# A change to a kernel

A Trainium2 kernel in raw Bass for eight cores. Each change is traced through the code before it is run; then its result is given, and at the end why.

## The inputs

From the reference program:

~~~python
D_MODEL = 1024
BATCH = 8
SEQ = 2048
DEPTH = 1
ATTN_HEADS = 8
QK_NOPE_DIM = 64
QK_ROPE_DIM = 32
QK_HEAD_DIM = QK_NOPE_DIM + QK_ROPE_DIM
V_HEAD_DIM = 64
Q_LORA_RANK = D_MODEL // 4
KV_LORA_RANK = D_MODEL // 8
ROPE_THETA = 10000.0
Q_BLOCK = 128
ATTN_WIDTH = ATTN_HEADS * V_HEAD_DIM
SSM_HEADS = 8
SSM_HEAD_DIM = 64
SSM_INNER = SSM_HEADS * SSM_HEAD_DIM
SSM_GROUPS = 2
SSM_STATE = 128
SSM_CONV = 5
SSM_CHUNK = 128
SSM_CONV_CH = SSM_INNER + 2 * SSM_GROUPS * SSM_STATE
D_MIX = ATTN_WIDTH + SSM_INNER
D_FF = 4 * D_MODEL
EPS = 1e-6
IN_SPLITS = (Q_LORA_RANK, KV_LORA_RANK, QK_ROPE_DIM, SSM_INNER, SSM_CONV_CH, 2 * SSM_HEADS)
IN_WIDTH = Q_LORA_RANK + KV_LORA_RANK + QK_ROPE_DIM + SSM_INNER + SSM_CONV_CH + 2 * SSM_HEADS
def setup_inputs(seed: int = 0) -> dict:
    key = jax.random.key(seed)
    ks = jax.random.split(key, 24)
    f32 = jnp.float32
    def nrm(k, shape, fan_in):
        return jax.random.normal(k, shape, f32) * (fan_in ** -0.5)
    def gain(k, shape):
        return 1.0 + 0.02 * jax.random.normal(k, shape, f32)
    x = jax.random.normal(ks[0], (BATCH, SEQ, D_MODEL), f32)
    positions = (jnp.arange(SEQ, dtype=jnp.int32)[None, :]
                 + jax.random.randint(ks[1], (BATCH, 1), 0, 4096, dtype=jnp.int32))
    a_log_fwd = jnp.log(jax.random.uniform(ks[13], (DEPTH, SSM_HEADS), f32, 1.0, 16.0))
    a_log_bwd = jnp.log(jax.random.uniform(ks[14], (DEPTH, SSM_HEADS), f32, 1.0, 16.0))
    def dt_bias(k):
        dt = jnp.exp(jax.random.uniform(k, (DEPTH, SSM_HEADS), f32, np.log(1e-3), np.log(1e-1)))
        return dt + jnp.log(-jnp.expm1(-dt))
    return {
        'x': x,
        'positions': positions,
        'ln_mix_g': gain(ks[2], (DEPTH, D_MODEL)),
        'w_in': nrm(ks[3], (DEPTH, D_MODEL, IN_WIDTH), D_MODEL),
        'q_a_norm_g': gain(ks[4], (DEPTH, Q_LORA_RANK)),
        'w_uq': nrm(ks[5], (DEPTH, Q_LORA_RANK, ATTN_HEADS * QK_HEAD_DIM), Q_LORA_RANK),
        'kv_a_norm_g': gain(ks[6], (DEPTH, KV_LORA_RANK)),
        'w_ukv': nrm(ks[7], (DEPTH, KV_LORA_RANK, ATTN_HEADS * (QK_NOPE_DIM + V_HEAD_DIM)), KV_LORA_RANK),
        'q_norm_g': gain(ks[8], (DEPTH, QK_HEAD_DIM)),
        'k_norm_g': gain(ks[9], (DEPTH, QK_HEAD_DIM)),
        'attn_out_norm_g': gain(ks[10], (DEPTH, ATTN_WIDTH)),
        'conv_w': nrm(ks[11], (DEPTH, SSM_CONV, 1, SSM_CONV_CH), SSM_CONV),
        'conv_b': 0.02 * jax.random.normal(ks[12], (DEPTH, SSM_CONV_CH), f32),
        'a_log_fwd': a_log_fwd,
        'a_log_bwd': a_log_bwd,
        'dt_bias_fwd': dt_bias(ks[15]),
        'dt_bias_bwd': dt_bias(ks[16]),
        'd_skip': gain(ks[17], (DEPTH, SSM_HEADS)),
        'ssm_norm_g': gain(ks[18], (DEPTH, SSM_INNER)),
        'w_out': nrm(ks[19], (DEPTH, D_MIX, D_MODEL), D_MIX),
        'ln_mlp_g': gain(ks[20], (DEPTH, D_MODEL)),
        'w_mlp_up': nrm(ks[21], (DEPTH, D_MODEL, D_FF), D_MODEL),
        'w_mlp_down': nrm(ks[22], (DEPTH, D_FF, D_MODEL), D_FF),
    }
~~~

## The kernel

This version passes the check below. Parts that the changes do not touch are left out, as marked.

~~~python
import math
from contextlib import ExitStack
import numpy as np
import concourse.bass as bass
import concourse.mybir as mybir
from concourse.bass_utils import run_bass_kernel_spmd
F32 = mybir.dt.float32
BF16 = mybir.dt.bfloat16
I32 = mybir.dt.int32
AF = mybir.ActivationFunctionType
ALU = mybir.AluOpType
AX = mybir.AxisListType
S = 2048
D = 1024
NT = 16
EPS = 1e-6
IN_W = 1968
C_LNMIX, C_LNMLP, C_QA, C_KVA, C_GK, C_GQ, C_GATT, C_GSSM, C_CONVB, C_CONVW, NCOL = 0, 8, 16, 18, 19, 20, 21, 29, 33, 41, 81
# ... lines 19 to 24 left out
def build_nc():
    nc = bass.Bass("TRN2", target_bir_lowering=False)
    x_d = nc.dram_tensor("x", [S, D], F32, kind="ExternalInput").ap()
    pos_d = nc.dram_tensor("pos", [128, NT], I32, kind="ExternalInput").ap()
    pcol_d = nc.dram_tensor("pcol", [128, NCOL], F32, kind="ExternalInput").ap()
    pbc_d = nc.dram_tensor("pbc", [128, NBC], F32, kind="ExternalInput").ap()
    cb_d = nc.dram_tensor("cb", [2, D], F32, kind="ExternalInput").ap()
    w_in_d = nc.dram_tensor("w_in", [D, IN_W], F32, kind="ExternalInput").ap()
    w_uq_d = nc.dram_tensor("w_uq", [256, 768], F32, kind="ExternalInput").ap()
    w_ukv_d = nc.dram_tensor("w_ukv", [128, 1024], F32, kind="ExternalInput").ap()
    w_out_d = nc.dram_tensor("w_out", [D, D], F32, kind="ExternalInput").ap()
# ... lines 36 to 41 stand in the diff
        sb = lambda name, shape, dt=F32: es.enter_context(nc.sbuf_tensor("s_" + name, shape, dt))
        s_a, s_v, s_g = sem("a_own"), sem("v_own"), sem("g_own")
        own = {"a": 0, "v": 0, "g": 0}
        def a_then(ins):
# ... lines 46 to 56 left out
        def bc(ap, n, axis, shape):
            return ap.unsqueeze(axis).to_broadcast(shape)
        pcol = sb("pcol", [128, NCOL])
        pbc = sb("pbc", [128, NBC])
        posi = sb("posi", [128, NT], I32)
        ident_b = sb("ident_b", [128, 128], BF16)
# ... lines 63 to 66 left out
        hT = sb("hT", [128, 8, S], BF16)
        BIG = sb("BIG", [128, 2, NT, 512])
        BIGb = BIG[:].bitcast(BF16)
        KT128 = BIGb[:, 1].rearrange("p a b -> p (a b)").rearrange("p (h s) -> p h s", s=S)
        KT = KT128[0:96]
        ident_f = BIG[:, 0, 15, 0:128]
        cw2 = sb("cw2", [128, 5, 8])
        d_par, g_const = sem("d_par"), sem("g_const")
        Y.dma_start(out=pcol[:], in_=pcol_d).then_inc(d_par, 16)
        Y.dma_start(out=pbc[:], in_=pbc_d).then_inc(d_par, 16)
        Y.dma_start(out=posi[:], in_=pos_d).then_inc(d_par, 16)
        PAR = 48
        g_then(G.memset(ident_f, 1.0))
        g_then(G.affine_select(out=ident_f, in_=ident_f, pattern=[[1, 128]], compare_op=ALU.is_equal,
                               fill=0.0, base=0, channel_multiplier=-1))
        G.tensor_copy(ident_b[:], ident_f).then_inc(g_const, 1)
# ... lines 83 to 86 left out
        def tk(t):
            return slice(t * 128, (t + 1) * 128)
# ... lines 89 to 91 left out
            return BIGb[:, 0, c, 512 + i * 128:512 + (i + 1) * 128]
        def zact(c):
            return BIGb[:, 1, c, 0:512]
        def prevb(c):
# ... lines 96 to 102 stand in the diff
            sbp = lambda name, shape, dt=F32: ph.enter_context(nc.sbuf_tensor("s_" + name, shape, dt, side="right"))
            Vt = sbp("Vt", [128, NT, 8, 65], BF16)
            wB = sbp("wB", [128, 8, 1040], BF16)
            with ExitStack() as ph2:
                sb2 = lambda name, shape, dt=F32: ph2.enter_context(nc.sbuf_tensor("s_" + name, shape, dt))
                ps2 = lambda name, shape, dt=F32: ph2.enter_context(nc.psum_tensor("p_" + name, shape, dt))
                posf = sb2("posf", [128, NT])
                tab = lambda i, n: BIG[:, 0, i:i + n, :].rearrange("p a b -> p (a b)")
                kcn = lambda ap: ap.rearrange("p (k c n) -> p k c n", c=NT, n=16)
                ang, kk, r1, sincos, tq, tkk = kcn(tab(6, 1)), kcn(tab(7, 1)), kcn(tab(8, 1)), kcn(tab(9, 1)), kcn(tab(10, 2)), kcn(tab(12, 2))
                wA = sb2("wA", [128, 8, 416], BF16)
# ... lines 114 to 120 stand in the diff
                rx = sb2("rx", [128, NT])
                ctm = [sb2(f"ctm{i}", [128, 384], BF16) for i in range(2)]
                cT = [sb2(f"cT{i}", [128, 384], BF16) for i in range(2)]
                st = sb2("st", [128, NT, 9])
                scrb = sb2("scrb", [128, 416], BF16)
                kpe = sb2("kpe", [128, NT, 32])
                kpr = sb2("kpr", [128, NT, 32])
                ktmp = sb2("ktmp", [128, 4, 16])
                scrk = sb2("scrk", [128, 512], BF16)
                scrq = sb2("scrq", [128, 768], BF16)
                ssk = sb2("ssk", [128, NT, 8])
                ssq = sb2("ssq", [128, NT, 8])
                rqk = sb2("rqk", [128, NT, 2, 8])
                kk2 = sb2("kk2", [128, 8])
                gqk = sb2("gqk", [128, 1])
                qr = sb2("qr", [128, 8, 32])
                qtmp = sb2("qtmp", [128, 4, 8, 16])
                Qtm = [sb2(f"Qtm{i}", [128, 8, 96], BF16) for i in range(2)]
                Ktm = [sb2(f"Ktm{i}", [128, 8, 128], BF16) for i in range(2)]
                psA = ps2("psA", [128, 512])
                ps_t = ps2("ps_t", [128, 1024], BF16)
                psQ = ps2("psQ", [128, 1024])
# ... lines 143 to 148 stand in the diff
                a_inv, v_r, g_eq, a_rq, v_gqk = sem("a_inv"), sem("v_r"), sem("g_eq"), sem("a_rq"), sem("v_gqk")
                p_A, a_cc, v_sums, v_kpe, g_kpr = sem("p_A"), sem("a_cc"), sem("v_sums"), sem("v_kpe"), sem("g_kpr")
                p_cT, a_cT, p_Q, p_K, p_V = sem("p_cT"), sem("a_cT"), sem("p_Q"), sem("p_K"), sem("p_V")
                a_sk, a_sq, a_V, v_rk, v_rq, v_rqr = sem("a_sk"), sem("a_sq"), sem("a_V"), sem("v_rk"), sem("v_rq"), sem("v_rqr")
                v_qn, v_Kn, g_Kr, g_Qr, p_Qt, g_ones = sem("v_qn"), sem("v_Kn"), sem("g_Kr"), sem("g_Qr"), sem("p_Qt"), sem("g_ones")
# ... lines 154 to 160 stand in the diff
                            Y.wait_ge(g_Kr, t + 1)
                            Y.dma_start_transpose(out=KT128[:, :, tk(t)], in_=Ktm[t % 2][:].rearrange("p h d -> p (h d)")).then_inc(d_KT[t % 2], 16)
                        t = step
                        if 0 <= t < NT:
                            Y.wait_ge(g_xn, t + 1)
                            Y.wait_ge(a_xn, t + 1)
                            Y.dma_start_transpose(out=hT[:, :, tk(t)], in_=xn[t % 2][:]).then_inc(d_hT[t % 2], 16)
                        t = step + 3
                        if t < NT:
                            Y.dma_start(out=xt[t % 3][:], in_=x_d[tk(t), :]).then_inc(d_x[t % 3], 16)
                def pool_set():
                    for dc in range(8):
                        G.dma_start(out=wA[:, dc, :], in_=w_in_d[dc * 128:(dc + 1) * 128, 0:416]).then_inc(d_wA, 16)
                    G.dma_start(out=wuq[:], in_=w_uq_d.rearrange("(c p) n -> p c n", p=128)).then_inc(d_wq, 16)
                    G.dma_start(out=wukv[:], in_=w_ukv_d).then_inc(d_wq, 16)
                def dve_set():
                    V.wait_ge(d_par, PAR)
                    v_then(V.tensor_copy(posf[:], posi[:]))
                    v_then(V.tensor_tensor(ang[:, 0], bc(pbc[:, B_INVF:B_INVF + 16], NT, 1, [128, NT, 16]),
                                           bc(posf[:], 16, 2, [128, NT, 16]), ALU.mult))
                    v_then(V.tensor_scalar(ang[:, 1], ang[:, 0], math.pi / 2, None, ALU.add))
                    v_then(V.tensor_scalar(kk[:], ang[:], 1.0 / TWO_PI, MAGIC, ALU.mult, ALU.add))
                    v_then(V.tensor_scalar(kk[:], kk[:], MAGIC, None, ALU.subtract))
                    v_then(V.scalar_tensor_tensor(r1[:], kk[:], -C1, ang[:], ALU.mult, ALU.add))
                    v_then(V.scalar_tensor_tensor(r1[:], kk[:], -C2, r1[:], ALU.mult, ALU.add))
                    V.tensor_scalar(r1[:], r1[:], math.pi, -math.pi, ALU.min, ALU.max).then_inc(v_rope, 1)
                    V.wait_ge(d_wA, 128)
                    V.tensor_tensor(wA[:], wA[:], bc(pcol[:, C_LNMIX:C_LNMIX + 8], 416, 2, [128, 8, 416]), ALU.mult).then_inc(v_wA, 1)
                def dve_wq():
                    V.wait_ge(d_wq, 32)
                    V.tensor_tensor(wuq[:], wuq[:], bc(pcol[:, C_QA:C_QA + 2], 768, 2, [128, 2, 768]), ALU.mult).then_inc(v_wq, 1)
                    V.tensor_scalar(wukv[:], wukv[:], pcol[:, C_KVA:C_KVA + 1], None, ALU.mult).then_inc(v_wq, 1)
                def pe1():
                    T.wait_ge(g_const, CONST)
                    for step in range(NT + 7):
# ... lines 196 to 205 left out
                        if 0 <= t < NT:
# ... lines 207 to 212 left out
                            for (lo, hi) in ((0, 512), (512, 768)):
                                for c in range(2):
                                    ins = T.matmul(psQ[:, lo:hi], lhsT=c_[:, tk(c)], rhs=wuq[:, c, lo:hi], start=c == 0, stop=c == 1)
# ... lines 216 to 226 left out
                        if 0 <= t < NT:
# ... lines 228 to 232 left out
                            for dc in range(8):
                                ins = T.matmul(psA[:, 0:416], lhsT=hT[:, dc, tk(t)], rhs=wA[:, dc, :], start=dc == 0, stop=dc == 7)
                            ins.then_inc(p_A, 1)
                        t = step - 3
                        if 0 <= t < NT:
                            T.wait_ge(a_cc, t + 1)
                            if t > 0:
                                T.wait_ge(a_cT, t)
# ... lines 241 to 246 stand in the diff
                    A.wait_ge(g_const, CONST)
                    for step in range(NT + 7):
                        t = step - 5
                        if 0 <= t < NT:
# ... lines 251 to 254 left out
                        if 0 <= t < NT:
# ... lines 256 to 260 left out
                            A.activation(sq_scr[:], xt[t % 3][:], AF.Square, scale=D ** -0.5, accum_out=ssx[:, t:t + 1]).then_inc(a_ss, 1)
# ... lines 262 to 274 left out
                        if 0 <= t < NT:
# ... lines 276 to 278 left out
                            A.mul(xn[t % 2][:, XH:D], xt[t % 3][:, XH:D], rx[:, t:t + 1]).then_inc(a_xn, 1)
# ... lines 280 to 303 left out
                            A.wait_ge(p_cT, t + 1)
                            if t >= 2:
                                A.wait_ge(p_V, t - 1)
                            A.copy(cT[t % 2][:], ps_t[:, 0:384]).then_inc(a_cT, 1)
# ... lines 308 to 319 stand in the diff
                            V.reciprocal(rx[:, t:t + 1], rx[:, t:t + 1]).then_inc(v_rx, 1)
                        t = step - 4
                        if 0 <= t < NT:
                            V.wait_ge(a_sk, t + 1)
                            V.tensor_reduce(ssk[:, t, :], scrk[:].rearrange("p (h d) -> p h d", d=64), AX.X, ALU.add).then_inc(v_rk, 1)
                            V.wait_ge(a_sq, t + 1)
                            V.tensor_reduce(ssq[:, t, :], scrq[:].rearrange("p (h d) -> p h d", d=96), AX.X, ALU.add).then_inc(v_rq, 1)
                        t = step - 4
                        if 0 <= t < NT:
# ... lines 329 to 336 left out
                            V.tensor_tensor(Qtm[t % 2][:, :, 0:64], q3[:, :, 0:64], bc(rqk[:, t, 0, :], 64, 2, [128, 8, 64]), ALU.mult)
                            if t > 0:
                                V.wait_ge(g_Qr, t)
                            V.tensor_tensor(qr[:], q3[:, :, 64:96], bc(rqk[:, t, 0, :], 32, 2, [128, 8, 32]), ALU.mult).then_inc(v_qn, 1)
                            if t >= 2:
                                V.wait_ge(d_KT[t % 2], 16 * (t // 2))
                            V.tensor_tensor(Ktm[t % 2][:, :, 0:64], psK[:].rearrange("p (h d) -> p h d", d=64), bc(rqk[:, t, 1, :], 64, 2, [128, 8, 64]),
# ... lines 344 to 349 stand in the diff
                            if t > 0:
                                V.wait_ge(v_sums, t)
                            c_ = ctm[t % 2]
# ... lines 353 to 358 left out
                def pool1():
# ... lines 360 to 362 left out
                    for half in range(2):
                        for tab, col_ in ((tq, B_GQR), (tkk, B_GKR)):
                            g_ = pbc[:, col_ + 16 * half:col_ + 16 * half + 16]
                            G.tensor_tensor(tab[:, 2 * half:2 * half + 2].rearrange("p k c n -> p (k c) n"), sincos[:].rearrange("p k c n -> p (k c) n"),
                                            bc(g_, 2 * NT, 1, [128, 2 * NT, 16]), ALU.mult).then_inc(g_tq, 1)
                    for t in range(NT):
                        G.memset(Vt[:, t, :, 64:65], 1.0).then_inc(g_ones, 1)
# ... lines 370 to 379 stand in the diff
                            G.wait_ge(v_rqr, t + 1)
                            if t >= 2:
                                G.wait_ge(d_KT[t % 2], 16 * (t // 2))
# ... lines 383 to 385 left out
                            G.tensor_tensor(Ktm[t % 2][:, :, 64:96], bc(kpr[:, t, :], 8, 1, [128, 8, 32]), bc(kk2[:], 32, 2, [128, 8, 32]),
                                            ALU.mult).then_inc(g_Kr, 1)
                        t = step - 5
                        if 0 <= t < NT:
# ... lines 390 to 395 left out
                            G.tensor_tensor(qtmp[:, 0:2], bc(qr[:, :, 0:16], 2, 1, [128, 2, 8, 16]), bc(tq[:, 0:2, t, :], 8, 2, [128, 2, 8, 16]), ALU.mult)
                            g_then(G.tensor_tensor(qtmp[:, 2:4], bc(qr[:, :, 16:32], 2, 1, [128, 2, 8, 16]), bc(tq[:, 2:4, t, :], 8, 2, [128, 2, 8, 16]),
                                                   ALU.mult))
                            G.tensor_tensor(Qtm[t % 2][:, :, 64:80], qtmp[:, 1], qtmp[:, 2], ALU.subtract)
                            G.tensor_tensor(Qtm[t % 2][:, :, 80:96], qtmp[:, 3], qtmp[:, 0], ALU.add).then_inc(g_Qr, 1)
                        t = step - 4
                        if 0 <= t < NT:
# ... lines 403 to 407 left out
                            G.tensor_tensor(ktmp[:, 0:2, :], bc(kp[:, 0:16], 2, 1, [128, 2, 16]), tkk[:, 0:2, t, :], ALU.mult)
                            g_then(G.tensor_tensor(ktmp[:, 2:4, :], bc(kp[:, 16:32], 2, 1, [128, 2, 16]), tkk[:, 2:4, t, :], ALU.mult))
                            G.tensor_tensor(kpr[:, t, 0:16], ktmp[:, 1, :], ktmp[:, 2, :], ALU.subtract)
                            G.tensor_tensor(kpr[:, t, 16:32], ktmp[:, 3, :], ktmp[:, 0, :], ALU.add).then_inc(g_kpr, 1)
                        t = step - 3
                        if 0 <= t < NT:
                            S_ = st[:, t, :]
                            G.wait_ge(v_sums, t + 1)
                            g_then(G.tensor_scalar(S_[:, 4:5], S_[:, 1:2], EPS, None, ALU.add))
                            G.tensor_scalar(S_[:, 7:8], S_[:, 2:3], 96 * EPS, S_[:, 4:5], ALU.add, ALU.mult)
                            G.tensor_scalar(S_[:, 3:4], S_[:, 0:1], EPS, EPS * EPS, ALU.mult, ALU.add).then_inc(g_eq, 1)
                        t = step
                        if 0 <= t < NT:
# ... lines 421 to 423 left out
                            G.tensor_tensor(xn[t % 2][:, 0:XH], xt[t % 3][:, 0:XH], rx[:, t:t + 1].to_broadcast([128, XH]), ALU.mult).then_inc(g_xn, 1)
# ... lines 425 to 449 left out
            g_wz, v_si = sem("g_wz"), sem("v_si")
            g_set, a_dt, v_da, p_acs, v_acs, a_exp5, v_wsb, v_x3, p_x3, v_T3 = (sem("g_set"), sem("a_dt"), sem("v_da"), sem("p_acs"), sem("v_acs"),
                sem("a_exp5"), sem("v_wsb"), sem("v_x3"), sem("p_x3"), sem("v_T3"))
            with ExitStack() as ph3:
                sb3 = lambda name, shape, dt=F32: ph3.enter_context(nc.sbuf_tensor("s_" + name, shape, dt, side="right"))
                ps3 = lambda name, shape, dt=F32: ph3.enter_context(nc.psum_tensor("p_" + name, shape, dt))
# ... lines 456 to 459 left out
                psX = ps3("psX", [128, 512])
                psC = ps3("psC", [128, 512])
# ... lines 462 to 467 left out
                brow = sb3("brow", [2, D], BF16)
                raw = [TABb[:, 2080 * i:2080 * i + S + 4] for i in range(2)]
                dg = [TABb[:, 4160 + 640 * i:4800 + 640 * i].rearrange("p (k c) -> p k c", c=128) for i in range(2)]
                th = [TABb[:, 5440 + 512 * i:5952 + 512 * i] for i in range(2)]
                p_L, a_E, p_PV, v_att = sem("p_L"), sem("a_E"), sem("p_PV"), sem("v_att")
                v_ssa, g_rs, v_attn, p_m, v_gatt = sem("v_ssa"), sem("g_rs"), sem("v_attn"), sem("p_m"), sem("v_gatt")
# ... lines 474 to 490 stand in the diff
                def beside(step):
                    return PACE[step - OFF] if 0 <= step - OFF < len(PACE) else ("", 0, 0, 0)
                def at(step, first, every, n):
                    k, r = divmod(step - first, every)
                    return k if r == 0 and 0 <= k < n else None
                def split(i):
                    return i // 128, i // 16 % 8, i % 16
                def pe2():
# ... lines 499 to 503 left out
                    for step in range(STEPS):
                        if step < N_IT:
                            qc, h, kt = split(step)
                            if step >= NPL:
# ... lines 508 to 524 stand in the diff
                        if kind == "C":
                            pc = conv_ps(i, j)
                            if q == 0:
                                T.wait_ge(v_dt, 1)
                                if n == 0:
                                    T.wait_ge(v_brow, 2)
# ... lines 531 to 541 stand in the diff
                            if cc >= 4:
                                if q == 0:
                                    T.matmul(pc[:], lhsT=brow[:, tk(cc)], rhs=ones_b[0:2, 0:1].to_broadcast([2, 512]), start=True, stop=False)
                                else:
                                    ins = T.matmul(pc[:], lhsT=dg[i % 2][:, k, :], rhs=raw[i % 2][:, j * 512 + k:j * 512 + k + 512], start=False, stop=q == 5)
                            else:
                                if q == 0:
                                    T.matmul(pc[:].rearrange("p (t c) -> p t c", c=128), lhsT=ones_b[0:2, :], rhs=bc(brow[:, tk(cc)], 4, 1, [2, 4, 128]),
                                             start=True, stop=False, skip_group_check=True)
                                else:
                                    for tl in range(4):
                                        o = (4 * j + tl) * 128 + k
                                        ins = T.matmul(pc[:, tk(tl)], lhsT=raw[i % 2][:, o:o + 128], rhs=dg[i % 2][:, k, :], start=False, stop=q == 5,
                                                       skip_group_check=True)
                            if q == 5:
                                ins.then_inc(p_c, 1)
                        if step == PR + 8:
                            T.wait_ge(v_da, 1)
                            T.wait_ge(g_set, 4)
                            T.wait_ge(v_si, 32)
                            for d_ in range(2):
                                T.matmul(psX[:, tk(d_)], lhsT=Tm[:, d_, :], rhs=da[:, d_].rearrange("p c h -> p (c h)"), start=True, stop=True)
                            T.matmul(psC[:, 0:256], lhsT=ones_f[:], rhs=fl(da), start=True, stop=True).then_inc(p_acs, 1)
                        if step == PR + 22:
                            for k, ps in ((0, psX), (1, psC)):
                                T.wait_ge(v_x3, k + 1)
                                T.wait_ge(v_acs, 2)
                                for b in range(8):
                                    ins = T.transpose(ps[:].bitcast(BF16)[0:96, tk(b)], X3[k][:, b].rearrange("p n r -> p (n r)"), ident_b[:])
                                ins.then_inc(p_x3, 1)
                        i = step - 3
                        if 0 <= i < N_IT:
# ... lines 574 to 578 left out
                            for qt in range(4):
                                ins = T.matmul(ps_o[hh % 2][:, qt, 0:65], lhsT=PT[i % NPT][:, tk(qt)], rhs=Vt[:, kt, h, :],
# ... lines 581 to 583 left out
                        if n is not None and n % 32 < 2:
                            qc, half = divmod(n, 32)
# ... lines 586 to 588 left out
                            for q2 in range(2):
                                for j in range(4):
                                    ins = T.transpose(ps_m[:, q2, tk(j)], attn[:, 2 * half + q2, tk(j)], ident_b[:])
                            ins.then_inc(p_m, 1)
                def act2():
                    A.wait_ge(v_QT, NT)
                    for step in range(STEPS):
                        i = step - 1
                        if 0 <= i < N_IT:
                            A.wait_ge(p_L, i + 1)
                            if i >= NPT:
                                A.wait_ge(p_PV, i - NPT + 1)
                            A.activation(PT[i % NPT][:], ps_l[i % NPL][:], AF.Exp, scale=1.0).then_inc(a_E, 1)
                        if step == OFF + 24:
                            A.wait_ge(v_dt, 1)
                            a_then(A.activation(a_bc[:], pbc[:, B_ALOG:B_ALOG + 16], AF.Exp))
                            A.mul(a_bc[:], a_bc[:], -1.0)
                            A.activation(dtx[:], dtx[:], AF.Exp).then_inc(a_dt, 1)
                        if step == PR:
# ... lines 608 to 616 left out
                        kind, i, j, q = beside(step - 2)
                        if kind == "C" and q == 5:
                            n = 4 * i + j
                            A.wait_ge(p_c, n + 1)
                            if n >= 2:
                                A.wait_ge(v_si, n - 1)
                            A.activation(th[n % 2], conv_ps(i, j)[:], AF.Tanh).then_inc(a_th, 1)
                def dve_conv():
                    V.tensor_scalar(cw2[:].rearrange("p k c -> p (k c)"), pcol[:, C_CONVW:C_CONVW + 40], 0.5, None, ALU.mult).then_inc(v_brow, 1)
# ... lines 626 to 629 left out
                    V.scalar_tensor_tensor(brow[:], cbr, 0.5, cbh, ALU.mult, ALU.subtract).then_inc(v_brow, 1)
                def sp2():
                    Y.wait_ge(v_QT, NT)
                    Y.wait_ge(d_KT[0], 8 * NT)
# ... lines 634 to 647 stand in the diff
                    for step in range(STEPS):
                        if step == PR + 4:
                            V.wait_ge(a_dt, 2)
                            V.tensor_tensor(da, dtsb, a_bc[:].rearrange("p (d h) -> p d h", h=8).unsqueeze(2).to_broadcast([128, 2, NT, 8]),
                                            ALU.mult).then_inc(v_da, 1)
                        if step == PR + 10:
                            V.wait_ge(p_acs, 1)
                            V.tensor_copy(PREP[:, 1], psX[:, 0:256]).then_inc(v_acs, 1)
                            V.tensor_copy(tot5, psC[:, 0:256]).then_inc(v_acs, 1)
# ... lines 657 to 673 left out
                        if step == PR + 25:
                            for k, (ps, to) in enumerate(((psX, acsT3), (psC, neguT3))):
# ... lines 676 to 704 left out
                        if n is not None and n % 32 < 2:
                            qc, half = divmod(n, 32)
                            V.wait_ge(p_m, 2 * qc + half + 1)
                            V.wait_ge(v_gatt, 1)
                            for q2 in range(2):
                                ins = V.tensor_tensor(QT[:, qc, 0:4, tk(2 * half + q2)], ps_m[:, q2, :].rearrange("p (j k) -> p j k", k=128), gatt[:], ALU.mult)
                            ins.then_inc(v_mixE, 1)
                        kind, i, j, q = beside(step - 1)
                        if kind == "D" and i == NT - 1:
                            V.wait_ge(p_dt, 1)
# ... lines 715 to 722 stand in the diff
                                    V.wait_ge(p_c, 4 * (i - 1))
# ... lines 724 to 735 stand in the diff
                            else:
                                V.scalar_tensor_tensor(BIGb[:, 0, 4 * j:4 * j + 4, tk(cc)], th[n % 2].rearrange("p (t c) -> p t c", c=128), 1.0,
                                                       conv_ps(i, j)[:].rearrange("p (t c) -> p t c", c=128), ALU.add, ALU.mult).then_inc(v_si, 1)
                def pool2():
                    G.wait_ge(v_QT, NT)
                    G.wait_ge(d_KT[0], 8 * NT)
                    G.wait_ge(d_KT[1], 8 * NT)
# ... lines 743 to 747 left out
                    for i in range(2):
                        G.memset(raw[i][:, 0:2], 0.0)
                        G.memset(raw[i][:, S + 2:S + 4], 0.0).then_inc(g_pad, 1)
# ... lines 751 to 760 left out
                    g_then(G.tensor_tensor(ident3[:], ident_b[:, 0:32], ident_b[:, 32:64], ALU.add))
                    G.tensor_tensor(ident3[:], ident3[:], ident_b[:, 64:96], ALU.add).then_inc(g_set, 1)
                    for qc in range(4):
                        G.wait_ge(v_ssa, qc + 1)
                        g_then(G.tensor_scalar(ssa[:, 0, :], ssa[:, 0, :], EPS, None, ALU.add))
                        G.tensor_tensor(ssa[:, 1, :], ssa[:, 0, :], mhalf[:], ALU.pow).then_inc(g_rs, 1)
                        if qc == 1:
                            G.wait_ge(p_L, 256)
                            for dc in range(8):
                                G.dma_start(out=QT[:, dc // 4, 4 + dc % 4, :], in_=w_in_d[dc * 128:(dc + 1) * 128, 416:928]).then_inc(d_wz, 16)
                            G.wait_ge(d_wz, 128)
                            for dc in range(8):
                                wz_ = QT[:, dc // 4, 4 + dc % 4, :]
                                G.tensor_scalar(wz_, wz_, pcol[:, C_LNMIX + dc:C_LNMIX + dc + 1], None, ALU.mult).then_inc(g_wz, 1)
# ... lines 775 to 786 left out
        d_wo, v_wo = sem("d_wo"), sem("v_wo")
        d_wup, d_wdn = [sem("d_wup0"), sem("d_wup1")], [sem("d_wdn0"), sem("d_wdn1")]
        d_hT6, p_u, a_rl, g_act, p_dn, v_acc, d_out = [sem("d_hT6_0"), sem("d_hT6_1")], sem("p_u"), sem("a_rl"), sem("g_act"), sem("p_dn"), sem("v_acc"), sem("d_out")
        with ExitStack() as ps_all:
# ... lines 791 to 812 left out
            def gains_up(fg):
                sl = fg % 2
                V.wait_ge(d_wup[sl], (32, 16)[sl] * (fg // 2 + 1))
                for dc in range(8):
                    w = wup0(dc) if sl == 0 else wup1[:, dc, :]
                    V.tensor_scalar(w, w, pcol[:, C_LNMLP + dc:C_LNMLP + dc + 1], None, ALU.mult).then_inc(v_gup, 1)
# ... lines 819 to 828 left out
            with ExitStack() as ph5:
# ... lines 830 to 846 left out
                p_t4, a_tr, p_z, a_z, p_cb, a_cb = sem("p_t4"), sem("a_tr"), sem("p_z"), sem("a_z"), sem("p_cb"), sem("a_cb")
                g_xw, p_st, v_sm, v_st, a_pv = sem("g_xw"), sem("p_st"), sem("v_sm"), sem("v_st"), sem("a_pv")
                p_zz, a_e = [sem("p_zzf"), sem("p_zzb")], [sem("a_ef"), sem("a_eb")]
                v_M, g_xd, p_y, p_yo, v_t1, g_ts, v_u = [sem("v_M0"), sem("v_M1")], sem("g_xd"), sem("p_y"), sem("p_yo"), sem("v_t1"), sem("g_ts"), sem("v_u")
                g_yg, a_sq5, g_r5, a_yn, d_mix = sem("g_yg"), sem("a_sq5"), sem("g_r5"), sem("a_yn"), [sem("d_mix0"), sem("d_mix1")]
                d_x6, p_o, v_xa = [sem("d_x6_0"), sem("d_x6_1")], [sem("p_o0"), sem("p_o1")], [sem("v_xa0"), sem("v_xa1")]
                a_xs, g_xn6, v_e6, v_r6, v_gup = sem("a_xs"), sem("g_xn6"), sem("v_e6"), sem("v_r6"), sem("v_gup")
                NB = NT - 1
                def pool_xw(n):
# ... lines 856 to 858 left out
                    G.tensor_tensor(h8(xsw[n % 2][:]), h8(xs(c)), bc(wsb[:, d_, c, :], 64, 2, [128, 8, 64]), ALU.mult).then_inc(g_xw, 1)
# ... lines 860 to 870 left out
                def dve_sm(n):
# ... lines 872 to 877 left out
                    V.tensor_tensor(h8(state[n % 2][:]), h8(state[(n - 1) % 2][:]), bc(cdec[:, d_, c, :], 64, 2, [128, 8, 64]), ALU.mult).then_inc(v_sm, 1)
                def dve_sa(n):
# ... lines 880 to 885 left out
                    else:
                        V.wait_ge(v_sm, n if n < NB else n - 1)
                        V.tensor_tensor(state[n % 2][:], state[n % 2][:], ps[:], ALU.add).then_inc(v_st, 1)
# ... lines 889 to 924 left out
                def act_cb(n):
# ... lines 926 to 928 left out
                    A.copy(hT[:, g, q * 512:(q + 1) * 512], ps_z[g][:]).then_inc(a_cb, 1)
                ZST = 6
                def sp5():
                    Y.wait_ge(v_mixE, 8)
                    for step in range(NT + 6):
                        c = step - 3
                        if 0 <= c < NT:
                            Y.wait_ge(a_yn, c + 1)
                            if c >= 4:
                                Y.wait_ge(p_o[0], c - 3)
                                Y.wait_ge(p_o[1], c - 3)
                            Y.dma_start_transpose(out=mixs[c % 4][:], in_=ynb[c % 2]).then_inc(d_mix[c % 2], 16)
                        t = step - 5
                        if 0 <= t < NT:
                            Y.wait_ge(g_xn6, t + 1)
                            Y.dma_start_transpose(out=hT[:, :, tk(t)], in_=xn6[t % 2]).then_inc(d_hT6[t % 2], 16)
                        t = step - 3
                        if 0 <= t < NT:
                            if t >= 2:
                                Y.wait_ge(v_xa[0], t - 1)
                                Y.wait_ge(v_xa[1], t - 1)
                            Y.dma_start(out=xt6[t % 2][:], in_=x_d[tk(t), :]).then_inc(d_x6[t % 2], 16)
                def pe4():
                    T.wait_ge(a_E, N_IT)
                    T.wait_ge(v_si, 32)
# ... lines 954 to 1070 left out
                def act4():
# ... lines 1072 to 1111 left out
                    def XS(t):
# ... lines 1113 to 1120 left out
                        A.activation(sq6, BIG[:, :, t, :], AF.Square, scale=D ** -0.5, accum_out=ss6[:, t:t + 1]).then_inc(a_xs, 1)
# ... lines 1122 to 1140 left out
                def dve4():
# ... lines 1142 to 1147 left out
                    for j in range(4):
                        V.tensor_scalar(wo[:, 4 + j, :], wo[:, 4 + j, :], pcol[:, C_GSSM + j:C_GSSM + j + 1], None, ALU.mult).then_inc(v_wo, 1)
                    V.wait_ge(a_cb, 8)
                    def M(g, c):
# ... lines 1152 to 1157 left out
                        V.tensor_tensor(Mt[g][:], Et[g][:], bc(hT[:, g, tk(c)], 8, 1, [128, 8, 128]), ALU.mult).then_inc(v_M[g], 1)
                    def T1(g, c):
# ... lines 1160 to 1165 left out
                        V.tensor_tensor(t1[:, lo:hi, g * 256:(g + 1) * 256].rearrange("p d (h k) -> p d h k", k=64),
                                        ps_yo[:].rearrange("p (d h k) -> p d h k", d=2, k=64)[:, lo:hi],
                                        bc(eacs[:, lo:hi, c, g * 4:g * 4 + 4], 64, 3, [128, hi - lo, 4, 64]), ALU.mult).then_inc(v_t1, 1)
                    def U(c):
# ... lines 1170 to 1175 left out
                        V.tensor_tensor(yg[c % 2][:], t1s[:], ps_y[:], ALU.add).then_inc(v_u, 1)
                    def XA(half, t):
# ... lines 1178 to 1182 left out
                        V.tensor_tensor(BIG[:, half, t, :], xt6[t % 2][:, cs], ps_o6[half][:], ALU.add).then_inc(v_xa[half], 1)
# ... lines 1184 to 1198 left out
                    V.tensor_scalar(ss6[:], ss6[:], EPS, None, ALU.add).then_inc(v_e6, 1)
                    V.wait_ge(v_e6, 1)
                    V.reciprocal(ss6[:], ss6[:]).then_inc(v_r6, 1)
                def pool4():
# ... lines 1203 to 1231 left out
                    def TS(c):
# ... lines 1233 to 1241 left out
                        else:
                            G.tensor_tensor(t1s[:], t1[:, 0], t1[:, 1], ALU.add).then_inc(g_ts, 1)
                    def XD(c):
# ... lines 1245 to 1248 left out
                        G.tensor_tensor(h8(xsd[c % 2]), h8(xs(c)), bc(pbc[:, B_DSKIP:B_DSKIP + 8], 64, 2, [128, 8, 64]), ALU.mult).then_inc(g_xd, 1)
# ... lines 1250 to 1273 left out
            with ExitStack() as ph7:
# ... lines 1275 to 1332 left out
                def dve6():
                    for n in range(NFG * 32):
# ... lines 1335 to 1340 left out
                        V.scalar_tensor_tensor(BIG[:, half, t, :], psD[n % 4], ss6[:, t:t + 1], BIG[:, half, t, :], ALU.mult, ALU.add).then_inc(v_acc, 1)
                        if n % 32 == 23 and n // 32 + 1 < NFG:
                            gains_up(n // 32 + 1)
                def sp6():
                    for t in range(NT):
                        Y.wait_ge(v_acc, 32 * (NFG - 1) + 2 * (t + 1))
                        Y.dma_start(out=out_d[tk(t), :].rearrange("p (a b) -> p a b", b=512), in_=BIG[:, :, t, :]).then_inc(d_out, 16)
                    Y.wait_ge(d_out, 16 * NT)
# ... lines 1349 to 1356 left out
def _host_params(inp, b):
    f = np.float32
    pcol = np.zeros((128, NCOL), f)
# ... lines 1360 to 1388 left out
def kernel(**inputs):
# ... lines 1390 to 1394 left out
    for b in range(8):
        pcol, pbc, pos = _host_params(inp, b)
# ... lines 1397 to 1409 left out
~~~

## The check

Each version is built for the chip and then run in the instruction-level simulator with its race detector on. The run must end, and the outputs must be finite and agree with the reference within bounds. A version can fail by a data race, a semaphore race, a deadlock, NaN or inf, wrong values, a read of memory that it has not written, or a refusal by the build. The simulator fills memory that was never written with NaN and refuses most reads of bytes that still belong to an earlier tile. The race detector takes semaphore waits and drains, with what follows from them, as order. Queue order serves between TensorE's matmuls and transposes, except in the row-tile case below; on another engine it does not order a compute instruction's write after an earlier compute instruction's read, whatever the distance. It also counts as data races, when nothing orders them, two engines on one PSUM bank and 32-partition quadrant, reads included; two matmuls from different row tiles of one tiling mode into one bank and quadrant; and two Pool instructions in which different Q7 cores both read or both write the same 16 partitions, the cores being counted from each operand's start partition. A wait on an engine's compute instruction covers its earlier compute instructions. Most reads of SBUF or PSUM bytes last written under another tensor's name are refused, padding included.

## Change 1, to the kernel above

~~~diff
--- before.py
+++ after.py
@@ -36,6 +36,7 @@
     w_up_d = nc.dram_tensor("w_up", [D, 4096], F32, kind="ExternalInput").ap()
     w_dn_d = nc.dram_tensor("w_dn", [4096, D], F32, kind="ExternalInput").ap()
     out_d = nc.dram_tensor("out", [S, D], F32, kind="ExternalOutput").ap()
+    xraw_d = nc.dram_tensor("xraw", [4, 128, S], BF16, kind="Internal").ap()
     T, A, V, G, Y = nc.tensor, nc.scalar, nc.vector, nc.gpsimd, nc.sync
     with ExitStack() as es:
         sem = lambda name: es.enter_context(nc.semaphore(name))
@@ -96,7 +97,8 @@
             return BIGb[:, 1, c, 512:1024]
         def b_tm(g, c):
             return QT[:, 2 + c // 8, 4 + c % 8 // 2, c % 2 * 256 + g * 128:c % 2 * 256 + (g + 1) * 128]
-        d_wB, v_wB = sem("d_wB"), sem("v_wB")
+        d_wBx, d_wB, v_wBx, v_wB = sem("d_wBx"), sem("d_wB"), sem("v_wBx"), sem("v_wB")
+        p_x1, v_x1, d_xs = sem("p_x1"), sem("v_x1"), [sem("d_xs0"), sem("d_xs1")]
         v_QT, d_KT, v_mixE = sem("v_QT"), [sem("d_KT0"), sem("d_KT1")], sem("v_mixE")
         phS = ExitStack()
         with ExitStack() as ph:
@@ -114,7 +116,7 @@
                 wuq = sb2("wuq", [128, 2, 768], BF16)
                 wukv = sb2("wukv", [128, 1024], BF16)
                 xt = [tab(2 * i, 2) for i in range(3)]
-                XH = 512
+                XH = 768
                 xn = [sb2(f"xn{i}", [128, D], BF16) for i in range(2)]
                 sq_scr = sb2("sq_scr", [128, D], BF16)
                 ssx = sb2("ssx", [128, NT])
@@ -143,6 +145,8 @@
                 psK = ps2("psK", [128, 512])
                 psV = ps2("psV", [128, 512])
                 ps_t2 = ps2("ps_t2", [128, 1024], BF16)
+                ps_x1 = ps2("ps_x1", [128, 512])
+                xst = [sb2(f"xst{i}", [128, 512], BF16) for i in range(2)]
                 v_rope, a_rope, g_tq, v_wA, v_wq = sem("v_rope"), sem("a_rope"), sem("g_tq"), sem("v_wA"), sem("v_wq")
                 d_wA, d_wq, d_x = sem("d_wA"), sem("d_wq"), [sem(f"d_x{i}") for i in range(3)]
                 a_ss, a_rx, v_rx, g_xn, a_xn, a_c2, d_hT = sem("a_ss"), sem("a_rx"), sem("v_rx"), sem("g_xn"), sem("a_xn"), sem("a_c2"), [sem("d_hT0"), sem("d_hT1")]
@@ -154,7 +158,12 @@
                 def sp1():
                     for t in range(3):
                         Y.dma_start(out=xt[t % 3][:], in_=x_d[tk(t), :]).then_inc(d_x[t % 3], 16)
-                    for step in range(NT + 5):
+                    for step in range(NT + 8):
+                        n = step - 8
+                        if 0 <= n < 16:
+                            q, g = divmod(n, 4)
+                            Y.wait_ge(v_x1, n + 1)
+                            Y.dma_start(out=xraw_d[g, :, q * 512:(q + 1) * 512], in_=xst[n % 2][:]).then_inc(d_xs[n % 2], 16)
                         t = step - 5
                         if 0 <= t < NT:
                             Y.wait_ge(v_Kn, t + 1)
@@ -241,6 +250,15 @@
                             for c in range(3):
                                 ins = T.transpose(ps_t[:, tk(c)], ctm[t % 2][:, tk(c)], ident_b[:])
                             ins.then_inc(p_cT, 1)
+                        n = step - 7
+                        if 0 <= n < 16:
+                            q, g = divmod(n, 4)
+                            T.wait_ge(v_wBx, min(n, 3) + 1)
+                            if n > 0:
+                                T.wait_ge(v_x1, n)
+                            for dc in range(8):
+                                ins = T.matmul(ps_x1[:], lhsT=wB[:, dc, tk(g)], rhs=hT[:, dc, q * 512:(q + 1) * 512], start=dc == 0, stop=dc == 7)
+                            ins.then_inc(p_x1, 1)
                 def act1():
                     A.wait_ge(v_rope, 1)
                     A.activation(sincos[:], r1[:], AF.Sin).then_inc(a_rope, 1)
@@ -308,12 +326,18 @@
                 def dve1():
                     dve_set()
                     V.tensor_tensor(gqk[:], pcol[:, C_GQ:C_GQ + 1], pcol[:, C_GK:C_GK + 1], ALU.mult).then_inc(v_gqk, 1)
-                    for step in range(NT + 7):
+                    for step in range(NT + 8):
                         t = step - 6
                         if 0 <= t < NT:
                             V.wait_ge(p_Qt, t + 1)
                             V.wait_ge(v_gqk, 1)
                             V.tensor_scalar(QT[0:96, t // 4, :, tk(t % 4)], ps_t2[0:96, :].rearrange("p (h k) -> p h k", k=128), gqk[0:96, 0:1], None, ALU.mult).then_inc(v_QT, 1)
+                        n = step - 8
+                        if 0 <= n < 16:
+                            V.wait_ge(p_x1, n + 1)
+                            if n >= 2:
+                                V.wait_ge(d_xs[n % 2], 16 * (n // 2))
+                            V.tensor_copy(xst[n % 2][:], ps_x1[:]).then_inc(v_x1, 1)
                         t = step
                         if 0 <= t < NT:
                             V.wait_ge(a_rx, t + 1)
@@ -344,6 +368,10 @@
                                             ALU.mult).then_inc(v_Kn, 1)
                         if step == 0:
                             dve_wq()
+                        g = step - 4
+                        if 0 <= g < 4:
+                            V.wait_ge(d_wBx, 16)
+                            V.tensor_tensor(wB[:, :, tk(g)], wB[:, :, tk(g)], bc(pcol[:, C_LNMIX:C_LNMIX + 8], 128, 2, [128, 8, 128]), ALU.mult).then_inc(v_wBx, 1)
                         t = step - 2
                         if 0 <= t < NT:
                             V.wait_ge(a_cc, t + 1)
@@ -370,10 +398,10 @@
                     for i in range(2):
                         G.memset(Ktm[i][:, :, 96:128], 0.0).then_inc(g_ones, 1)
                     for step in range(NT + 7):
-                        if step == 4:
-                            for dc in range(8):
-                                G.dma_start(out=wB[:, dc, 0:1024], in_=w_in_d[dc * 128:(dc + 1) * 128, 928:1952]).then_inc(d_wB, 16)
-                            G.dma_start(out=wB[:, :, 1024:1040], in_=w_in_d[:, 1952:1968].rearrange("(c p) n -> p c n", p=128)).then_inc(d_wB, 16)
+                        if step == 1:
+                            G.dma_start(out=wB[:, :, 0:512], in_=w_in_d[:, 928:1440].rearrange("(c p) n -> p c n", p=128)).then_inc(d_wBx, 16)
+                        if step == 6:
+                            G.dma_start(out=wB[:, :, 512:1040], in_=w_in_d[:, 1440:1968].rearrange("(c p) n -> p c n", p=128)).then_inc(d_wB, 16)
                         t = step - 5
                         if 0 <= t < NT:
                             G.wait_ge(g_kpr, t + 1)
@@ -474,17 +502,20 @@
                 d_cb, g_m2, v_brow = sem("d_cb"), sem("g_m2"), sem("v_brow")
                 cbr, cbh = att[0:2, 0:2, :].rearrange("p a n -> p (a n)"), att[0:2, 2:4, :].rearrange("p a n -> p (a n)")
                 m2 = sb3("m2", [2, 1])
-                p_dt, v_dt, p_x, v_raw, v_dg, p_c, a_th = sem("p_dt"), sem("v_dt"), sem("p_x"), sem("v_raw"), sem("v_dg"), sem("p_c"), sem("a_th")
+                d_raw, p_dt, v_dt, p_x, v_raw, v_dg, p_c, a_th = sem("d_raw"), sem("p_dt"), sem("v_dt"), sem("p_x"), sem("v_raw"), sem("v_dg"), sem("p_c"), sem("a_th")
                 g_pad, d_wz = sem("g_pad"), sem("d_wz")
                 N_IT = 4 * 8 * NT
                 STEPS = N_IT + 32
-                CC = (4, 5, 6, 7, 0, 1, 2, 3)
+                CC = (4, 0, 5, 1, 6, 2, 7, 3)
                 OFF = 16
-                PACE = [("D", t, 0, 0) for t in range(NT)]
+                work = [("D", t, 0, 0) for t in range(NT)]
                 for i in range(9):
                     for j in range(4):
-                        PACE += [("X", i, j, q) for q in range(8)] if i < 8 else []
-                        PACE += [("C", i - 1, j, q) for q in range(6)] if i > 0 else []
+                        work += [("X", i, j, q) for q in range(8)] if i < 8 and i % 2 == 0 else []
+                        work += [("C", i - 1, j, q) for q in range(6)] if i > 0 else []
+                PACE = []
+                for w in range(0, len(work), 3):
+                    PACE += work[w:w + 3] + [("", 0, 0, 0)]
                 def conv_ps(i, j):
                     return psX if i == 7 and j % 2 == 1 else psC
                 PR = 484
@@ -508,17 +539,18 @@
                                 T.wait_ge(a_E, step - NPL + 1)
                             T.matmul(ps_l[step % NPL][:], lhsT=KT[:, h, tk(kt)], rhs=QT[0:96, qc, h, :], start=True, stop=True).then_inc(p_L, 1)
                         kind, i, j, q = beside(step)
-                        n, cc = 4 * i + j, CC[i % 8]
+                        n, nx, cc = 4 * i + j, 2 * i + j, CC[i % 8]
                         if kind == "D":
                             if i == 0:
                                 T.wait_ge(v_wB, 8)
+                                T.wait_ge(v_x1, 16)
                             for dc in range(8):
                                 ins = T.matmul(psC[:, 16 * i:16 * i + 16], lhsT=hT[:, dc, tk(i)], rhs=wB[:, dc, 1024:1040], start=dc == 0, stop=dc == 7)
                             if i == NT - 1:
                                 ins.then_inc(p_dt, 1)
                         if kind == "X":
-                            if q == 0 and n > 0:
-                                T.wait_ge(v_raw, n)
+                            if q == 0 and nx > 0:
+                                T.wait_ge(v_raw, nx)
                             ins = T.matmul(psX[:], lhsT=wB[:, q, tk(cc)], rhs=hT[:, q, j * 512:(j + 1) * 512], start=q == 0, stop=q == 7)
                             if q == 7:
                                 ins.then_inc(p_x, 1)
@@ -531,11 +563,14 @@
                                 elif i < 7 or j == 0:
                                     T.wait_ge(v_si, n)
                                 elif j == 1:
-                                    T.wait_ge(v_raw, 32)
+                                    T.wait_ge(v_raw, 16)
                                 else:
                                     T.wait_ge(v_si, n - 1)
                                 if j == 0:
-                                    T.wait_ge(v_raw, 4 * i + 4)
+                                    if i % 2 == 0:
+                                        T.wait_ge(v_raw, 2 * i + 4)
+                                    else:
+                                        T.wait_ge(d_raw, 16 * (i // 2 + 1))
                                     T.wait_ge(v_dg, i + 1)
                                     T.wait_ge(g_pad, 2)
                             k = q - 1
@@ -634,14 +669,20 @@
                     Y.wait_ge(d_KT[1], 8 * NT)
                     Y.wait_ge(a_V, NT)
                     Y.dma_start(out=cbr, in_=cb_d).then_inc(d_cb, 16)
+                    Y.wait_ge(d_xs[0], 128)
+                    Y.wait_ge(d_xs[1], 128)
+                    for i in range(1, 8, 2):
+                        if i >= 2:
+                            Y.wait_ge(p_c, 4 * (i - 1))
+                        Y.dma_start(out=raw[i % 2][:, 2:S + 2], in_=xraw_d[CC[i]]).then_inc(d_raw, 16)
                 def dve2():
                     V.wait_ge(d_KT[0], 8 * NT)
                     V.wait_ge(d_KT[1], 8 * NT)
                     V.wait_ge(a_V, NT)
                     V.wait_ge(g_Qr, NT)
-                    V.wait_ge(d_wB, 144)
+                    V.wait_ge(d_wB, 16)
                     for dc in range(8):
-                        V.tensor_scalar(wB[:, dc, :], wB[:, dc, :], pcol[:, C_LNMIX + dc:C_LNMIX + dc + 1], None, ALU.mult).then_inc(v_wB, 1)
+                        V.tensor_scalar(wB[:, dc, 512:1040], wB[:, dc, 512:1040], pcol[:, C_LNMIX + dc:C_LNMIX + dc + 1], None, ALU.mult).then_inc(v_wB, 1)
                     V.tensor_copy(gatt[:], bc(pcol[:, C_GATT:C_GATT + 4], 128, 2, [128, 4, 128])).then_inc(v_gatt, 1)
                     dve_conv()
                     V.wait_ge(v_brow, 2)
@@ -715,8 +756,7 @@
                             V.tensor_tensor(dtx[:], psC[:, 0:256].rearrange("p (t h) -> p t h", h=16), bc(pbc[:, B_DTB:B_DTB + 16], NT, 1, [128, NT, 16]),
                                             ALU.add).then_inc(v_dt, 1)
                         if kind == "X" and q == 7:
-                            n = 4 * i + j
-                            V.wait_ge(p_x, n + 1)
+                            V.wait_ge(p_x, 2 * i + j + 1)
                             if j == 0:
                                 V.wait_ge(g_pad, 2)
                                 if i >= 2:
@@ -724,12 +764,15 @@
                             V.tensor_copy(raw[i % 2][:, 2 + j * 512:2 + (j + 1) * 512], psX[:]).then_inc(v_raw, 1)
                             if j == 2:
                                 V.wait_ge(v_brow, 1)
-                                V.tensor_tensor(dg[i % 2], bc(ident_b[:], 5, 1, [128, 5, 128]), bc(cw2[:, :, CC[i]], 128, 2, [128, 5, 128]),
+                                V.tensor_tensor(dg[0], bc(ident_b[:], 5, 1, [128, 5, 128]), bc(cw2[:, :, CC[i]], 128, 2, [128, 5, 128]),
                                                 ALU.mult).then_inc(v_dg, 1)
                         kind, i, j, q = beside(step - 3)
                         if kind == "C" and q == 5:
                             n, cc = 4 * i + j, CC[i]
                             V.wait_ge(a_th, n + 1)
+                            if i % 2 == 0 and j == 1:
+                                V.tensor_tensor(dg[1], bc(ident_b[:], 5, 1, [128, 5, 128]), bc(cw2[:, :, CC[i + 1]], 128, 2, [128, 5, 128]),
+                                                ALU.mult).then_inc(v_dg, 1)
                             if cc >= 4:
                                 V.scalar_tensor_tensor(BIGb[:, 0, 4 * j:4 * j + 4, 512 + (cc - 4) * 128:512 + (cc - 3) * 128], th[n % 2].rearrange("p (t c) -> p t c", c=128), 1.0,
                                                        psC[:].rearrange("p (t c) -> p t c", c=128), ALU.add, ALU.mult).then_inc(v_si, 1)
~~~

### Trace

**Step 1. The diff, hunk by hunk.**
- `xraw_d`: new internal DRAM tensor [4,128,2048], BF16.
- Semaphores `d_wBx`, `v_wBx`, `p_x1`, `v_x1`, `d_xs[2]`.
- `XH` 512→768: Pool scales 768 columns of `xn`, ACT 256.
- `ps_x1` (one bank) and `xst[2]` (1 KiB each) added to phase 1.
- `sp1`: NT+8 steps; stores `xst` to `xraw_d`.
- `pe1`: matmul group n at step n+7 into `ps_x1`.
- `dve1`: copies `ps_x1` to `xst` at step n+8; scales `wB` 0:512 at steps 4 to 7.
- `pool1`: `wB` loaded as 0:512 (step 1) and 512:1040 (step 6).
- Phase 2: `CC` reordered, X only for even i, a blank after every three PACE items, `nx`, new `v_raw` counts, `d_raw`.
- `sp2`: waits on `d_xs`, loads odd `raw`.
- `dve2`: scales only 512:1040; `dg[1]` built at C, even i, j == 1.

**Step 2. Space.** PSUM in phase 1: psA 1, ps_t 1, psQ 2, psK 1, psV 1, ps_t2 1, ps_x1 1, so 8 banks, which fits. For SBUF, `hT` 32768, `BIG` 65536, `Vt` 16640 and `wB` 16640 are printed. If QT is 32768, as its indices suggest, the visible total is near 209,500 bytes of about 212,800 with `xst`. Lines 63 to 66 are left out, so the exact total cannot be formed; nothing printed shows an overflow.

**Step 3. wB.** The step 1 load casts F32 to BF16 on the Pool queue, and the Trainium skill's DMA page ties a cast to that path. `d_wBx` reaches 16 once and DVE waits for 16. Scaling g=0..3 raises `v_wBx` to 1..4; PE waits `min(n, 3) + 1`. The second load touches 512:1040 only, and `V.wait_ge(d_wB, 16)` matches its single DMA. Closed.

**Step 4. hT for the x matmul.** n=0 at step 7 reads tiles 0..3; n=4 at step 11 reads 4..7; n=15 at step 22 reads 12..15. Earlier in `pe1` the `psA` group reads the same tiles; its step offset and wait are left out, but DVE uses its sums at `step - 2`, so those tiles were waited on. Nothing printed contradicts the order.

**Step 5. ps_x1 and xst inside phase 1.** PE waits `v_x1` ≥ n before overwriting. DVE n=2 waits `d_xs[0]` ≥ 16, and n=15 waits `d_xs[1]` ≥ 112, that is, stores 1,3,…,13. Slot reuse is right. The last two stores, n=14 and n=15, are waited on by no line of `dve1`.

**Step 6. xraw and raw.** Each `d_xs` receives 8×16 = 128, and SP waits 128 on both, so the DRAM reads follow the writes. `d_raw` for i=1,3,5,7 is 16,32,48,64. The i=3 load waits `p_c` 8, which follows PE's wait for `d_raw` 16, so increments of two loads do not mix. Pads 0:2 and S+2:S+4 are disjoint from the load.

**Step 7. Conv counts.** Even i: `v_raw` 2i+4 = 4,8,12,16; `nx` = 2i+j; the i=7 wait of 16 agrees. `v_dg` goes 1 (X0 j2), 2 (C0 j1), 3 (X2 j2), 4 (C2 j1), in the order PE asks for. `dg[0]` for i=2 follows `p_c` 4, after all of C0. `dg[1]` for i=3 follows a tanh later than C1. Closed.

**Step 8. Length of PACE.** Work is 16 + 4·32 + 8·24 = 336 items, 448 with blanks, the last at step 462, before PR = 484. D ends at step 36, and ACT's `v_dt` wait is at step 40. Closed.

**Step 9. Can adjacent C groups lock PE against DVE?** With no X between them, C2 occupies work 128..151. C2 j0 q5 is work 133, PACE 177, step 193; j1 q0 is work 134, PACE 178, step 194. There PE waits `v_si` 9, which DVE gives at step 196. PE's PV for iteration 191, the last of a head, stands after that wait in step 194. If DVE waits for that head at its step 194, 195 or 196, ahead of the conv code, neither moves. That DVE line is left out (657 to 704), so this is a real danger but not proved. The same alignment recurs at step 210 (work 146).

**Step 10. Who frees xst for phase 2?** `xst` belongs to `ph2` and is the last printed left-side tile. `Vt` and `wB` hold the right 33,280 bytes, and `sb3` tiles (`side="right"`) are taken beneath them, growing down into the bytes that `ph2` gave up. By the estimate of step 2, `xst` ends about 3.3 KB under that edge, so an early `sb3` tile very probably lies on it. The last accesses to `xst` are DVE's copy at n=15 and the SP stores n=14,15. Which phase 2 writers are ordered after them?
- `act2` begins with `A.wait_ge(v_QT, NT)`, met at DVE step 21, before copies 14 and 15 at steps 22 and 23. Its first `PT` writes then need only `p_L`.
- PE asks for `v_x1` 16 only at the first D, step 16, and never for `d_xs`.
- `pool2` and `dve2` wait on `d_KT` and other phase 1 counts, not on the last `d_xs`.
- SP issues `Y.dma_start(out=cbr, ...)` before its `d_xs` waits. The DMA page says DMAs through one queue are not ordered.

The explicit phase-start waits suggest no barrier between phases. The first order on the stores for other engines is PE's `d_raw` wait at C1, work 80, step 122. An earlier write to those bytes is unordered with the store's read.

**Step 11. Who frees the ps_x1 bank?** It was the free eighth bank before. The `ps3` tiles have no `side="right"`, so they are taken from the left as the `ps2` tiles were, and one of them takes the top bank, where `ps_x1`, last on the left, should be. If that is a `ps_l` tile, PE writes it at steps 0 to 15 while DVE may still be reading `ps_x1` for n=15. PE's `v_x1` 16 wait at step 16 covers a tile that PE first writes after it, such as `psX` or `psC`, but not the first `ps_l` writes. The PSUM page counts a TensorE write against a VectorE read in one bank and quadrant as a collision. The allocation order is in lines left out, so this is a second, less certain place.

**Step 12. XH and the rest.** Both parts of `xn` still signal `g_xn` and `a_xn`, which SP waits on before the transpose. The SP store and odd `raw` load are BF16 to BF16, so no cast on that queue. `ps_x1` is the only PSUM operand of its copy. Closed.

**Step 13. Weighing.** The inner bookkeeping of the new path holds. The weak place is the phase boundary: the last `xst` stores, and possibly the last `ps_x1` read, are not waited on by the engines that reuse that memory. This would be met at the start of phase 2, before the possible lock at step 194. Both rest partly on unseen lines; a data race is the leading forecast, with deadlock second.

Verdict before the run: it fails with a data race (chance of passing: 17 in 100).

### Result

The version failed with a data race.

~~~text
RaceCondition: Single-core race (core 0)
WRITE(s_PT2) without proper synchronization with prior op WRITE(s_xst1) which is DVE instruction #224, but this WRITE is only synchronized with DVE instructions through #223.
Prior Instruction I-2518 : DVE TensorCopy out=[dt.bfloat16@s_xst1_set:[[512, 128], [1, 512]]] in=[dt.float32@p_ps_x1_set:[[512, 128], [1, 512]]]  update:S[v_x1]++1
Current Instruction I-7039 : ACT Activation out=[dt.bfloat16@s_PT2_set:[[512, 128], [1, 512]]] in=[dt.float32@p_ps_l2_set:[[512, 128], [1, 512]], 0, 1, 0] func=ActivationFunctionType.Exp  update:S[a_E]++1
~~~

## Trying a fix

Step 10 found this fault: ACT I-7039 writes `s_PT2` over `s_xst1`, whose DVE #224 write is likely copy n=15, ordered only through #223. The final `d_xs` counts cover copies and stores, and on PE also step 11's bank, so every engine needs them before phase 2.

~~~diff
--- before.py
+++ after.py
@@ -528,4 +528,6 @@
                     return i // 128, i // 16 % 8, i % 16
                 def pe2():
+                    T.wait_ge(d_xs[0], 128)
+                    T.wait_ge(d_xs[1], 128)
                     T.wait_ge(v_QT, NT)
                     T.wait_ge(d_KT[0], 8 * NT)
@@ -627,4 +629,6 @@
                             ins.then_inc(p_m, 1)
                 def act2():
+                    A.wait_ge(d_xs[0], 128)
+                    A.wait_ge(d_xs[1], 128)
                     A.wait_ge(v_QT, NT)
                     for step in range(STEPS):
@@ -669,7 +673,7 @@
                     Y.wait_ge(d_KT[1], 8 * NT)
                     Y.wait_ge(a_V, NT)
-                    Y.dma_start(out=cbr, in_=cb_d).then_inc(d_cb, 16)
                     Y.wait_ge(d_xs[0], 128)
                     Y.wait_ge(d_xs[1], 128)
+                    Y.dma_start(out=cbr, in_=cb_d).then_inc(d_cb, 16)
                     for i in range(1, 8, 2):
                         if i >= 2:
@@ -677,4 +681,6 @@
                         Y.dma_start(out=raw[i % 2][:, 2:S + 2], in_=xraw_d[CC[i]]).then_inc(d_raw, 16)
                 def dve2():
+                    V.wait_ge(d_xs[0], 128)
+                    V.wait_ge(d_xs[1], 128)
                     V.wait_ge(d_KT[0], 8 * NT)
                     V.wait_ge(d_KT[1], 8 * NT)
@@ -781,4 +787,6 @@
                                                        conv_ps(i, j)[:].rearrange("p (t c) -> p t c", c=128), ALU.add, ALU.mult).then_inc(v_si, 1)
                 def pool2():
+                    G.wait_ge(d_xs[0], 128)
+                    G.wait_ge(d_xs[1], 128)
                     G.wait_ge(v_QT, NT)
                     G.wait_ge(d_KT[0], 8 * NT)
~~~

Each `d_xs` ends at 8 × 16 = 128, and its stores follow all sixteen copies, so the `xst` and `ps_x1` reuse is ordered on every engine. All those increments come from phase 1 programs, so the new waits add no cycle. The main risk is the hidden lock of step 9: PE at step 194 waits for `v_si` 9, given at DVE step 196, while a left-out DVE head wait likely stands at 194 to 196. That weighs heavily. Chance of passing: 36 in 100.

The patched version deadlocked.

~~~text
DeadlockException: Deadlock detected!
simulate(): machine quiescent with 5 timeline(s) still parked — deadlock:
  Core 0: PE waits for DVE, DVE waits for PE.
  Core 0: PE is stuck at I-4240 (EventSemaphore, just before kernel.py:581): v_si (Sem163) is 8 and must be >= 9. DVE I-8821 (TensorScalarPtr, kernel.py:783) would add 1, but comes 6 instructions after I-8815, where DVE is stuck; 23 more instructions would add to it.
  Core 0: DVE is stuck at I-8815 (EventSemaphore, just before kernel.py:731): p_PV (Sem176) is 191 and must be >= 192. PE I-4246 (Matmult, kernel.py:617) would add 1, but comes 6 instructions after I-4240, where PE is stuck; 320 more instructions would add to it.
[cut]
~~~

### A second try, on top of the first

The first patch removed the race; the lock it hid now shows. PE at I-4240 wants `v_si` 9 from DVE I-8821, while DVE at I-8815 wants `p_PV` 192, PE's PV for iteration 191; the message is cut after these two. The change dropped odd X groups, so even C groups follow each other in `psC`. C2 j1 starts at PE step 194 and waits for j0's reader, at DVE step 196; that PV also stands in PE step 194. Step 210 repeats it. A repair must give adjacent groups different banks. No X runs during even C groups, so `psX` can take their even j, leaving `psC` for the last; C7 does likewise. The next X then needs `v_si` 4i-5, and DVE must read `conv_ps(i, j)`.

~~~diff
--- before.py
+++ after.py
@@ -518,5 +518,5 @@
                     PACE += work[w:w + 3] + [("", 0, 0, 0)]
                 def conv_ps(i, j):
-                    return psX if i == 7 and j % 2 == 1 else psC
+                    return psX if (i % 2 == 0 or i == 7) and j % 2 == 0 else psC
                 PR = 484
                 def beside(step):
@@ -554,4 +554,6 @@
                             if q == 0 and nx > 0:
                                 T.wait_ge(v_raw, nx)
+                            if q == 0 and j == 0 and i >= 2:
+                                T.wait_ge(v_si, 4 * i - 5)
                             ins = T.matmul(psX[:], lhsT=wB[:, q, tk(cc)], rhs=hT[:, q, j * 512:(j + 1) * 512], start=q == 0, stop=q == 7)
                             if q == 7:
@@ -563,9 +565,7 @@
                                 if n == 0:
                                     T.wait_ge(v_brow, 2)
-                                elif i < 7 or j == 0:
+                                elif i % 2 == 1 and i < 7:
                                     T.wait_ge(v_si, n)
-                                elif j == 1:
-                                    T.wait_ge(v_raw, 16)
-                                else:
+                                elif n > 1:
                                     T.wait_ge(v_si, n - 1)
                                 if j == 0:
@@ -782,5 +782,5 @@
                             if cc >= 4:
                                 V.scalar_tensor_tensor(BIGb[:, 0, 4 * j:4 * j + 4, 512 + (cc - 4) * 128:512 + (cc - 3) * 128], th[n % 2].rearrange("p (t c) -> p t c", c=128), 1.0,
-                                                       psC[:].rearrange("p (t c) -> p t c", c=128), ALU.add, ALU.mult).then_inc(v_si, 1)
+                                                       conv_ps(i, j)[:].rearrange("p (t c) -> p t c", c=128), ALU.add, ALU.mult).then_inc(v_si, 1)
                             else:
                                 V.scalar_tensor_tensor(BIGb[:, 0, 4 * j:4 * j + 4, tk(cc)], th[n % 2].rearrange("p (t c) -> p t c", c=128), 1.0,
~~~

C2 j1 now waits for `v_si` 8, which the message shows reached. Every `v_si` wait of PE now looks back past at least six other work items, so DVE no longer needs a later PV first. Bank reuse stays covered: C0 j1 follows `v_dt`, even j0 follows the last X through `v_raw`, and C7 j0 follows C6 j2. The risks are a miscount in this rotation and a later fault not yet reached, such as the odd `raw` loads. Chance of passing: 77 in 100.

The patched version passed the check.

The pass confirms both cures together; the patched version was not run on a chip. All five engines now hold phase 2 for the last store. "every engine needs them" is a guess: the run named only ACT. "its stores follow all sixteen copies" is false of `d_xs[0]`: its last store, n=14, waits for `v_x1` 15. Only the last store of `d_xs[1]` waits for all sixteen, so the two waits together cover them. "must give adjacent groups different banks" is too strong: wider spacing would serve. "Every `v_si` wait of PE" is false: at PR + 8 the wait for `v_si` 32 has no later item before it, only 30 steps.

## Why change 1 failed

The first rule is in the skill overview: engines run in parallel and only semaphores order them. Before the change, `A.wait_ge(v_QT, NT)` came after the last DVE instruction of `dve1`, so it covered all of them. The copy n=15 now comes two steps later. PE's n=15 group runs `T.wait_ge(v_x1, n)`, so copies 0 to 14 reach ACT through `p_L`; copy 15 does not. PE asks for `v_x1` 16 only at its first D, step 16, after the `p_L` that releases the Exp into `PT[2]`.

The hazard exists on the chip: a late copy could overwrite probabilities, or an early Exp could corrupt the bytes waiting to be stored. Harm depends on timing and was not run.

The second rule is that an engine's waits are met in program order. A wait for another engine's later work locks when that engine first needs something that stands behind the wait. Before the change, up to C6, the eight X items between two C groups kept the reader of `psC` ahead of the next group, and C7, which has no X items, used two banks in turn. C7 j0 alone followed C6 j3 in `psC` with nothing between; its wait stood at step 456, where no head's last PV stands behind it in the same step.

The trace in hindsight. The forecast was right, with the right cause; step 10 decided it. It left out that PE's n=15 wait already carries copy 14 to ACT, so the uncovered DVE copy is n=15 alone.

Steps 2 and 10 rested on an estimated layout; the first message confirms the overlap of `xst` with a phase 2 tile.

Step 11 guessed the bank order. The first message names `ps_x1` only as the source of the copy, so it does not show the reuse of its bank. The patched version has PE wait for both `d_xs` before `ps_l` is written, so its pass does not settle whether that overlap was a fault.

Step 9's lock rested on an unseen DVE line and was called not proved. The second run proved it: PE stood before `v_si` 9, and DVE stood before the end of the head of iteration 191. The patched version has C2 j1 wait for `v_si` 8. The alignment at step 210 was mended by the same lines and was not run alone.

To carry over. When a change adds a late producer to one phase's buffer, check every engine that writes the reused bytes in the next phase for a wait reaching the producer's last write and the last DMA read; a reuse wait inside the loop stops as many trips short as the buffer has slots. When a change removes work between two users of one bank, check that the second user's wait does not stand before something that the bank's reader waits for first.
